# A change to a kernel

A Trainium2 kernel in raw Bass. Each change is traced through the code before it is run; then its result is given, and at the end why.

## The inputs

From the reference program:

~~~python
D_MODEL = 1024
BATCH = 1
SEQ = 512
DEPTH = 2
N_A_LAYERS = DEPTH // 2
N_B_LAYERS = DEPTH - N_A_LAYERS
SSM_GROUP = 16
SSM_GROUPS = D_MODEL // SSM_GROUP
SSM_STATE = 64
SSM_CHUNK = 128
DT_MIN = 1e-3
DT_MAX = 1e-1
HEAD_DIM = 64
N_HEADS = D_MODEL // HEAD_DIM
N_KV_HEADS = N_HEADS // 4
GQA_GROUP = N_HEADS // N_KV_HEADS
WINDOW = 128
ATTN_BLOCK = 128
ROPE_THETA = 500000.0
ROT_DIM = HEAD_DIM // 4
D_FF = 4 * D_MODEL
PLE_DIM = 256
RMS_EPS = 1e-6
NEG_INF = -1e30
RET_HEADS = 8
RET_DK = 64
RET_DV = 128
RET_CHUNK = 128
CONV_W = 1024
CONV_K = 3
MLA_HEADS = 8
MLA_NOPE = 128
MLA_ROPE = 64
MLA_DV = 128
Q_LORA = 384
KV_LORA = 256
ROPE_BASE = 10000.0
EPS = 1e-6
N_EVEN = (DEPTH + 1) // 2
N_ODD = DEPTH // 2
RET_QK = RET_HEADS * RET_DK
RET_V = RET_HEADS * RET_DV
EVEN_SPLITS = (RET_QK, RET_QK, RET_V, RET_V, CONV_W, CONV_W, CONV_W, CONV_W)
EVEN_IN = sum(EVEN_SPLITS)
EVEN_MIX = RET_V + CONV_W
MLA_QK = MLA_NOPE + MLA_ROPE
MLA_V = MLA_HEADS * MLA_DV
def setup_inputs(seed=0):
    out = dict(first_inputs(seed))
    for name, value in second_inputs(seed + 1).items():
        if name != "x":
            out[name + "_2"] = value
    return out
def setup_inputs(seed=0):
    import zlib
    import numpy as np
    out = dict(_drawn_inputs(seed))
    spreads = {}
    factors = {'norm_mix': 3.442,
     'ssm_lambda_re': 8.0,
     'kv_norm': 5.161,
     'attn_sinks': 3.323,
     'norm_ple': 8.0,
     'post_norm_2': 2.852,
     'even_conv_b_2': 8.0,
     'ret_gn_2': 5.016,
     'q_a_norm_2': 8.0,
     'kv_a_norm_2': 4.708}
    for name, (base, spread) in spreads.items():
        noise = np.random.default_rng([zlib.crc32(name.encode()), seed]).standard_normal(out[name].shape)
        drawn = base * np.exp(spread * noise) if base else spread * noise
        out[name] = __import__('jax').numpy.asarray(drawn.astype(out[name].dtype))
    for name, factor in factors.items():
        out[name] = (out[name] * factor).astype(out[name].dtype)
    return out
~~~

## The kernel

This version passes the check below. Parts that the changes do not touch are left out, as marked.

~~~python
from contextlib import ExitStack
import numpy as np
import concourse.bass as bass
from concourse import mybir
F32 = mybir.dt.float32
FR = mybir.dt.float32r
I32 = mybir.dt.int32
ALU = mybir.AluOpType
ACT = mybir.ActivationFunctionType
AX_X = mybir.AxisListType.X
P = 128
TOK = 512
D = 1024
KT = D // P
# ... lines 15 to 19 left out
GR, GH, NST = 64, 16, 64
ST = P // GH
NC = TOK // ST
# ... lines 23 to 28 left out
NB = TOK // P
RH, RDK = 8, 64
MH, MN, MR = 8, 128, 64
QL, KL = 384, 256
RING = 4
SLOTS = 4
LEAD = RING - 1
PHASES = [
    ("proj0", 2, 4), ("glu", 16, 1),
# ... lines 38 to 44 stand in the diff
_s = _g = _o = 0
for _name, _n, _k in PHASES:
    S0[_name], SEG0[_name], OUT0[_name], NSTR[_name], SEGS[_name] = _s, _g, _o, _n, _k
    _s, _g, _o = _s + _n, _g + _n * _k, _o + N_OUT.get(_name, _n * _k)
NS = _s
assert NS % RING == 0
# ... lines 51 to 57 stand in the diff
CC = {}
_c = 0
for _name, _n in [("ident", P), ("perm1", P), ("perm2", P), ("permz", P), ("ones", P),
# ... lines 61 to 70 left out
NGC = _c
# ... lines 72 to 77 left out
class Chain:
    def __init__(self, eng, sem):
        self.eng, self.sem, self.n, self.at = eng, sem, 0, None
    def now(self):
        return self.n if self.at is None else self.n + self.at[0] * self.at[1]
    def link(self, ins):
        ins.then_inc(self.sem, 1)
        self.n += 1
        self.eng.wait_ge(self.sem, self.now())
    def each(self, i, per):
        self.at, self.first = (i, per), self.n
    def done(self, count):
        assert self.n - self.first == self.at[1], (self.n - self.first, self.at[1])
        self.n, self.at = self.first + self.at[1] * count, None
def program(nc, a):
    with ExitStack() as top:
        def sem(name):
            return top.enter_context(nc.semaphore(name))
        def area(stack, name, shape, dt=F32):
            return stack.enter_context(nc.sbuf_tensor(name, shape, dt))
        ps = top.enter_context(nc.psum_tensor("ps", [P, 8, 512], F32))
        NRM, SX, SY, SZ = 4, 5, 6, 7
        raw = area(top, "raw", [P, RING, D])
        cst = area(top, "cst", [P, NCC])
        gp = area(top, "gp", [P, NGC])
        with ExitStack() as s5:
# ... lines 104 to 115 left out
            T = area(s5, "T", [P, ST * GH, GR])
            S = area(s5, "S", [P, GR, NC])
            u = area(s5, "u", [P, GR, NC])
            bB = area(s5, "bB", [P, 2, GR * GH])
# ... lines 120 to 127 left out
            blk = area(s5, "blk", [P, P])
            gch = area(s5, "gch", [P, GR])
# ... lines 130 to 136 left out
        rcos = area(main, "rcos", [P, TOK])
        rsin = area(main, "rsin", [P, TOK])
        ev = area(main, "ev", [P, 2, TOK])
        sg = area(main, "sg", [P, TOK])
        sq = area(main, "sq", [P, TOK])
        acc = area(main, "acc", [P, TOK])
        std = area(main, "std", [P, TOK])
        rstd = area(main, "rstd", [P, TOK])
        cols = area(main, "cols", [P, 64])
        X = {}
        def pair(stack, name, tiles=KT):
            X[name] = (area(stack, name + "h", [P, tiles, TOK], FR), area(stack, name + "l", [P, tiles, TOK], FR))
        pair(main, "A")
        with ExitStack() as st:
# ... lines 151 to 156 left out
            with ExitStack() as st2:
                q1 = area(st2, "q1", [P, 8, TOK])
# ... lines 159 to 165 left out
            with ExitStack() as st2:
# ... lines 167 to 171 left out
                cy = area(st2, "cy", [P, TOK])
            with ExitStack() as st2:
                ybuf = area(st2, "ybuf", [P, KT, TOK])
        with ExitStack() as st2:
# ... lines 176 to 178 left out
            rmask = area(st2, "rmask", [P, RH, P])
            xi = area(st2, "xi", [P, 4, P])
        with ExitStack() as st:
            qn = area(st, "qn", [P, MH, TOK])
            kn = area(st, "kn", [P, MH, TOK])
# ... lines 184 to 192 stand in the diff
        raw_in = [sem(f"raw_in{r}") for r in range(RING)]
        hi_ready = sem("hi_ready")
        lo_ready = sem("lo_ready")
        seg_done = sem("seg_done")
        evac = sem("evac")
        x_hi = sem("x_hi")
        x_lo = sem("x_lo")
# ... lines 200 to 205 stand in the diff
        rope_ps = sem("rope_ps")
        rope_done = sem("rope_done")
        vt_ps = sem("vt_ps")
        vt_done = sem("vt_done")
        silu_done = sem("silu_done")
        dve_ch, act_ch, pool_ch = sem("dve_ch"), sem("act_ch"), sem("pool_ch")
        in_cst, in_lam, in_bc, in_x, in_d = sem("in_cst"), sem("in_lam"), sem("in_bc"), sem("in_x"), sem("in_d")
        in_h, in_p, in_pos = sem("in_h"), sem("in_p"), sem("in_pos")
        in_y = [sem(f"in_y{sl}") for sl in range(NSL)]
        in_a1, in_rt, in_cm = sem("in_a1"), sem("in_rt"), sem("in_cm")
        fin, out_sem = sem("fin"), sem("out_sem")
        tabs, ang, sq_x, ss_x, ss_ps, std_x, u_ready = (sem(n) for n in ("tabs", "ang", "sq_x", "ss_x", "ss_ps", "std_x", "u_ready"))
        c_ready = sem("c_ready")
        u_gain, turns, w_ready = sem("u_gain"), sem("turns"), sem("w_ready")
        e_ready, e_used, et_ps, et_sb, v_ps, v_sb, vp, z_ready, zp, s_ready = (
            sem(n) for n in ("e_ready", "e_used", "et_ps", "et_sb", "v_ps", "v_sb", "vp", "z_ready", "zp", "s_ready"))
        kst_ready, t_zero, toep, g_ready, y_ps, yg_ready = (sem(n) for n in ("kst_ready", "t_zero", "toep", "g_ready", "y_ps", "yg_ready"))
        y_out = [sem("y_out0"), sem("y_out1")]
        sc_ps, sc_out, p_ready, pt_ps, pt_ready, o_ps, o_out = (sem(n) for n in ("sc_ps", "sc_out", "p_ready", "pt_ps", "pt_ready", "o_ps", "o_out"))
        rk_ps, rs_ps, rk_sb, rs_sb, rkv_ps, rpv, r_ps, r_out = (
            sem(n) for n in ("rk_ps", "rs_ps", "rk_sb", "rs_sb", "rkv_ps", "rpv", "r_ps", "r_out"))
        def C(name):
            return cst[:, CC[name]]
        def gain(name, m):
            return gp[:, GC[name].start + m:GC[name].start + m + 1]
        eps = C("eps")
        U1 = 8 * 2 * 2
# ... lines 233 to 238 stand in the diff
        @block.sync
# ... lines 240 to 252 stand in the diff
            sp.wait_ge(t_zero, 1)
            for t in range(ST):
                sp.dma_start(T[GH * (ST - 1 - t):P, GH * t:GH * (t + 1), :], kst[0:GH * (t + 1), :, :]).then_inc(toep, 16)
            sp.wait_ge(s_ready, NSL)
            sp.dma_start(ev[:, :, :], a["p"][0, :, :, :]).then_inc(in_p, 16)
            sp.dma_start(h[:, :, :], a["xfm"]).then_inc(in_h, 16)
            sp.dma_start(rcos[:, :].bitcast(I32), a["pos"].partition_broadcast(P)).then_inc(in_pos, 16)
            def back(sl):
                sp.wait_ge(y_out[sl % 2], 16 * (sl // 2 + 1))
# ... lines 262 to 264 left out
            for sl in range(NSL):
                sp.wait_ge(yg_ready, sl + 1)
                sp.dma_start(ysc[sl, :, :], yg[:, sl % 2, :]).then_inc(y_out[sl % 2], 16)
# ... lines 268 to 270 left out
            sp.dma_start(rmask[:, :, :], a["rmask"]).then_inc(in_rt, 16)
            sp.dma_start(xi[:, :, :], a["xi"]).then_inc(in_rt, 16)
            with sp.Fori(1, NS // RING) as i:
                for r in range(RING):
                    sp.wait_ge(lo_ready, RING * i + (r - RING + 1))
# ... lines 276 to 281 left out
        def _(pool):
# ... lines 283 to 288 left out
            for half in range(2):
# ... lines 290 to 292 left out
                for k in range(LEVELS):
# ... lines 294 to 301 left out
                    last = nc.gpsimd.tensor_tensor(Wsn[:, gs, m:2 * m], s3, s4, ALU.add)
# ... lines 303 to 312 left out
        def _(act):
# ... lines 314 to 339 left out
            def split_strip(t, seg, slot=None, turn=None):
                if slot is None:
                    slot, turn = t % RING, t // RING + 1
# ... lines 343 to 346 left out
            def ahead(name, l):
                t = S0[name] + l + LEAD
                if t < NS:
                    split_strip(t, SEG0[name] + SEGS[name] * l)
            def ahead_loop(name, i, j):
                t = S0[name] + j + LEAD
                split_strip(None, SEG0[name] + SEGS[name] * j + SEGS[name] * RING * i, t % RING, t // RING + 1 + i)
# ... lines 354 to 358 left out
            def high(dst, m, src, scale=None):
                if scale is None:
                    nc.scalar.activation(X[dst][0][:, m, :], src, ACT.Copy).then_inc(x_hi, 1)
                else:
                    nc.scalar.activation(X[dst][0][:, m, :], src, ACT.Copy, scale=scale).then_inc(x_hi, 1)
                xs[0] += 1
            def root(n):
                nrm[0] += 1
                act.wait_ge(nrm_ps, nrm[0])
                nc.scalar.activation(std[:, :], ps[:, NRM, :], ACT.Sqrt, bias=eps, scale=1.0 / n).then_inc(nrm_std, 1)
# ... lines 369 to 399 left out
            def mlp(layer):
                root(D)
                for kind, c in (("up", 0), ("up", 1), ("down", 0), ("up", 2), ("down", 1), ("up", 3), ("down", 2), ("down", 3)):
                    name = f"{kind}{layer}_{c}"
                    if kind == "up":
                        dst = X["AC"[c % 2]][0]
# ... lines 406 to 422 left out
            def gate(layer):
                root(D)
                for m in range(KT):
                    ahead(f"gate{layer}", m)
                    act.wait_ge(evac, OUT0[f"gate{layer}"] + m + 1)
# ... lines 428 to 438 left out
            act.wait_ge(seg_done, SEG0["kv"])
            act.wait_ge(x_lo, XT["kvq"] + 16)
            act.dma_start(rope1[:, :, :], a["rope1"]).then_inc(in_a1, 16)
            act.dma_start(msk1[:, :, :], a["msk1"]).then_inc(in_a1, 16)
# ... lines 443 to 457 stand in the diff
                asked()
                for n in range(2):
                    nc.scalar.activation(sm1[:, un % SLOTS, n, :], sm1[:, un % SLOTS, n, :], ACT.Exp, bias=cols[:, q0 + 4 + n:q0 + 5 + n],
                                         scale=float(HD) ** -0.5, accum_out=cols[:, q0 + 6 + n:q0 + 7 + n])
# ... lines 462 to 473 stand in the diff
                    m = un // 4 - 1
                    act.wait_ge(o_ps, m + 1)
# ... lines 476 to 481 stand in the diff
                nc.scalar.activation(sq[:, :], h[:, m, :], ACT.Square)
                high("B", m, h[:, m, :], gain("mlp1", m))
            for l in range(2):
                ahead("proj1", l)
# ... lines 486 to 493 left out
            nc.scalar.activation(std[:, :], sq[:, :], ACT.Sqrt, bias=eps, scale=1.0 / D).then_inc(nrm_std, 1)
            for l in range(2, 8):
                ahead("even", l)
            def value(n, dst, m):
                act.wait_ge(vt_ps, n + 1)
                nc.scalar.copy(dst[:, :, m * P:(m + 1) * P], ps[:, SZ, :].rearrange("p (n d) -> p n d", n=NB)).then_inc(vt_done, 1)
# ... lines 500 to 511 left out
            for t in range(8):
# ... lines 513 to 527 left out
                act.wait_ge(evac, E0 + 24 + 4 * t + 4)
# ... lines 529 to 531 left out
            act.wait_ge(seg_done, SEG0["eout"])
            for hh in range(RH):
                act.wait_ge(r_out, hh + 1)
                high("C", hh, sgr[:, hh, :])
            def post(name):
                for m in range(KT):
                    for l in ((2 * m, 2 * m + 1) if name == "eout" else (m,)):
                        ahead(name, l)
                    act.wait_ge(evac, OUT0[name] + m + 1)
                    answer(nc.scalar.activation(sq[:, :], (ybuf if name == "eout" else ybuf3)[:, m, :], ACT.Square))
                root(D)
            post("eout")
# ... lines 544 to 567 stand in the diff
            for l in range(NSTR["kvb"]):
                ahead("kvb", l)
# ... lines 570 to 572 left out
            def exp3(un):
                n, q0 = (un % NB + 1) * P, 8 * (un % SLOTS)
# ... lines 575 to 593 stand in the diff
        def _(pe):
            nrm = [0]
            pe.wait_ge(in_d, 48)
            pe.wait_ge(in_cst, 32)
            pe.wait_ge(ss_x, 1)
            nc.tensor.matmul(ps[:, NRM, 0:NC], blk[:, :], ssum[:, 0, :], start=True, stop=True).then_inc(ss_ps, 1)
            def second_turn(sl):
# ... lines 601 to 603 left out
                nc.tensor.matmul(ps[:, SZ, :], C("permz"), z2[:, :], start=True, stop=True).then_inc(zp, 1)
            for sl in range(NSL):
# ... lines 606 to 627 left out
                nc.tensor.matmul(ps[:, SY, :], C("permz"), vsb[:, :], start=True, stop=True).then_inc(vp, 1)
# ... lines 629 to 642 left out
            def product(slot, k, bank, xh, xl, first, last):
                w = slice(k * P, (k + 1) * P)
                out = ps[:, bank, :]
# ... lines 646 to 652 stand in the diff
                for k in range(KT):
# ... lines 654 to 660 stand in the diff
                        for j in range(RING):
                            strip(name, RING * i + j, j, x, xt, step)
                else:
                    for l in range(n):
                        strip(name, l, l, x, xt, step)
                        if l == 1:
                            between()
            def short_strip(name, l, per, k_tiles, x, xt, x0=0):
                slot = (S0[name] + l) % RING
                pe.wait_ge(lo_ready, S0[name] + l + 1)
                for q in range(per):
                    o = OUT0[name] + per * l + q
                    if o >= RING:
                        pe.wait_ge(evac, o - RING + 1)
                    for k in range(k_tiles):
                        pe.wait_ge(x_lo, xt + x0 + k + 1)
                        last = product(slot, q * k_tiles + k, o % RING, X[x][0][:, x0 + k, :], X[x][1][:, x0 + k, :], k == 0, k == k_tiles - 1)
                    last.then_inc(seg_done, 1)
            def norm(src=None, bank=NRM):
                nrm[0] += 1
                pe.wait_ge(ssq_ready, nrm[0])
                nc.tensor.matmul(ps[:, bank, :], C("ones"), acc[:, :] if src is None else src, start=True, stop=True).then_inc(nrm_ps, 1)
# ... lines 683 to 689 left out
            def partners(n, perm, src, bank):
                nc.tensor.matmul(ps[:, bank, :], C(perm), src, start=True, stop=True).then_inc(rope_ps, 1)
            def transposes(src, bank, n=NB):
                for k in range(n):
                    last = nc.tensor.transpose(ps[:, bank, k * P:(k + 1) * P], src[:, k * P:(k + 1) * P], C("ident"))
                return last
            for l in range(2):
                short_strip("proj0", l, 4, 2, "C", XT["p0"])
# ... lines 698 to 705 stand in the diff
                if j:
# ... lines 707 to 712 stand in the diff
                if un >= 2:
                    pe.wait_ge(sc_out, un - 1)
                for k in range(2):
                    n = un % 2 * 2 + k
                    last = nc.tensor.matmul(ps[:, un % 2, k * 256:(k + 1) * 256], q1[r, m, n * P:(n + 1) * P],
                                            k1[r, m // 4, n * P:(n + 2) * P], start=True, stop=True)
                last.then_inc(sc_ps, 1)
            def values1(un):
# ... lines 721 to 723 left out
                if un == 0:
                    pe.wait_ge(vt_done, 2)
                if un % 4 == 0 and m >= 2:
                    pe.wait_ge(x_lo, XT["o"] + m - 1)
                for k in range(2):
                    n = un % 2 * 2 + k
                    for kb in range(2):
# ... lines 731 to 733 left out
                        last = nc.tensor.matmul(ps[r, SX + m % 2, n * P:(n + 1) * P], v, pt1[:, un % 2, (2 * k + kb) * P:(2 * k + kb + 1) * P],
                                                start=(kb == 0 or n == 0), stop=(kb == 1))
                if un % 4 == 3:
                    last.then_inc(o_ps, 1)
            for un in range(3):
# ... lines 739 to 746 stand in the diff
                pe.wait_ge(p_ready, un + 1)
                if un >= 2:
# ... lines 749 to 755 left out
            strips("wo", "A", XT["o"])
# ... lines 757 to 759 left out
            def even(l):
# ... lines 761 to 795 left out
            def ret_keys_values(jp):
                pe.wait_ge(rk_sb, jp + 1)
                for n in range(NB - 1):
                    for b in range(2):
                        hh = 2 * jp + b
# ... lines 801 to 803 left out
            def ret_out(jp, b):
                hh, r = 2 * jp + b, slice(64 * b, 64 * b + 64)
# ... lines 806 to 827 left out
            with pe.Fori(0, 2) as i:
                for j in range(8):
                    slot, bank = (S0["eout"] + j) % RING, (OUT0["eout"] + j // 2) % RING
                    pe.wait_ge(lo_ready, S0["eout"] + j + 1 + 8 * i)
                    if j % 2 == 0:
                        pe.wait_ge(evac, OUT0["eout"] + j // 2 - RING + 1 + 4 * i)
                    x, xt = ("A", XT["conv"]) if j % 2 == 0 else ("C", XT["ret"])
                    for k in range(KT):
                        if j < 2:
                            pe.wait_ge(x_lo, xt + k + 1)
# ... lines 838 to 856 stand in the diff
                        pe.wait_ge(vt_done, 10 + m)
                        transposes(ev[:, m % 2, :], SZ).then_inc(vt_ps, 1)
            for m in range(4):
# ... lines 860 to 866 stand in the diff
                pe.wait_ge(rope_done, 19 + hh // 2 + 1)
                if un >= 2:
# ... lines 869 to 871 left out
                nc.tensor.matmul(ps[:, un % 2, 0:keys], qr[r, hh // 2, qs], kr[r, 0:keys], start=False, stop=True).then_inc(sc_ps, 1)
            def values3(un):
                hh, n = un // NB, un % NB
                pe.wait_ge(pt_ready, U1 + un + 1)
                if un == 0:
                    pe.wait_ge(vt_done, 18)
                if n == 0 and hh >= 2:
                    pe.wait_ge(o_out, hh - 1)
                for kb in range(n + 1):
                    last = nc.tensor.matmul(ps[:, SX + hh % 2, n * P:(n + 1) * P], v3[:, kb, hh * P:(hh + 1) * P], ev[:, un % 2, kb * P:(kb + 1) * P],
                                            start=(kb == 0), stop=(kb == n))
                if n == NB - 1:
                    last.then_inc(o_ps, 1)
# ... lines 885 to 890 stand in the diff
                if un >= 2:
                    pe.wait_ge(pt_ready, U1 + un - 1)
                transposes(sm3[:, un % SLOTS, :], 2 + un % 2, un % NB + 1).then_inc(pt_ps, 1)
# ... lines 894 to 900 stand in the diff
            ch = Chain(dve, dve_ch)
            V = nc.vector
            asks, given, nrm, xs = [0], [0], [0], [0]
# ... lines 904 to 1070 left out
            def ask(ins):
                ins.then_inc(to_act, 1)
                asks[0] += 1
# ... lines 1074 to 1076 left out
            def out_ready(name, o, ends=1):
                dve.wait_ge(seg_done, SEG0[name] + ends * (o + 1))
            def bank(name, o):
                return ps[:, (OUT0[name] + o) % RING, :]
            def low(dst, m, src, g=None):
                xs[0] += 1
                dve.wait_ge(x_hi, xs[0])
                hi, lo = X[dst][0][:, m, :].bitcast(F32), X[dst][1][:, m, :]
                if g is None:
                    V.tensor_tensor(lo, src, hi, ALU.subtract).then_inc(x_lo, 1)
                else:
                    V.scalar_tensor_tensor(lo, src, g, hi, ALU.mult, ALU.subtract).then_inc(x_lo, 1)
            adds = [0]
            def start_sum():
                V.memset(acc[:, :], 0.0).then_inc(acc_add, 1)
                adds[0] += 1
            def add_square(last):
# ... lines 1094 to 1106 stand in the diff
                ch.link(V.tensor_tensor(s2, part_bank, sin, ALU.mult))
                V.tensor_tensor(dst, s1, s2, ALU.add).then_inc(rope_done, 1)
            dve.wait_ge(in_p, 16)
            for k in range(2):
                low("C", k, ev[:, k, :])
            for m in range(KT):
                out_ready("proj0", m)
                V.tensor_copy(ple[:, m, :], bank("proj0", m)).then_inc(evac, 1)
                xs[0] += 1
                dve.wait_ge(x_hi, xs[0])
                V.tensor_tensor(X["A"][1][:, m, :].rearrange("p (c t) -> p c t", t=ST), yfm[:, m, :, :].rearrange("p t c -> p c t"),
                                X["A"][0][:, m, :].bitcast(F32).rearrange("p (c t) -> p c t", t=ST), ALU.subtract).then_inc(x_lo, 1)
# ... lines 1119 to 1167 left out
            def gate(layer):
                name = f"gate{layer}"
                if layer == 1:
                    ch.link(V.tensor_tensor(finpre, gp[:, GC["fin"]], gp[:, GC["pre0"]], ALU.mult))
# ... lines 1172 to 1175 left out
                def finish(m):
# ... lines 1177 to 1180 left out
                    else:
                        low("C", m, h[:, m, :], finpre[:, m:m + 1])
                        add_square(m == KT - 1)
                        last = V.tensor_tensor(acc2, acc2, cy[:, :], ALU.add)
# ... lines 1185 to 1188 left out
                for m in range(KT + 1):
# ... lines 1190 to 1193 left out
                    if m < KT:
# ... lines 1195 to 1197 left out
                        dve.wait_ge(to_act, asks[0])
            mlp(0)
            gate(0)
            root()
            dve.wait_ge(seg_done, SEG0["kv"])
# ... lines 1203 to 1211 stand in the diff
                rotate(j, kv1[:, j, :], k1[:, j, P:], ps[:, SX + j, :], rc, rs, ev[:, 0, :], ev[:, 1, :])
                dve.wait_ge(rope_done, j + 1)
            def rotate_q(m):
                rotate(2 + m, q1[:, m, :], q1[:, m, :], ps[:, SZ, :], rc, rs, ev[:, 0, :], ev[:, 1, :])
            def masked_max(un):
# ... lines 1217 to 1220 left out
                V.tensor_tensor(sm1[:, un % SLOTS, :, :], ps[:, un % 2, :].rearrange("p (n k) -> p n k", n=2), msk, ALU.add).then_inc(sc_out, 1)
# ... lines 1222 to 1225 left out
            def normed(un):
                q0 = 16 * (un % SLOTS)
                rsum, es, dn, rc_ = (cols[:, q0 + k:q0 + k + 2] for k in (6, 8, 10, 12))
                answered()
                ch.link(V.tensor_tensor(dn, rsum, es, ALU.add))
                ch.link(V.reciprocal(rc_, dn))
# ... lines 1232 to 1242 stand in the diff
                    rotate_q(un // 4 + 1)
                if un + 2 < U1:
                    if un + 2 >= SLOTS:
                        dve.wait_ge(pt_ps, un + 3 - SLOTS)
                    masked_max(un + 2)
# ... lines 1248 to 1254 stand in the diff
                out_ready("wo", m)
                V.tensor_tensor(h[:, m, :], bank("wo", m), h[:, m, :], ALU.add).then_inc(evac, 1)
                dve.wait_ge(evac, OUT0["wo"] + m + 1)
                low("B", m, h[:, m, :], gain("mlp1", m))
                add_square(m == KT - 1)
            for o in range(8):
                out_ready("proj1", o)
                V.tensor_copy(ple[:, o, :], bank("proj1", o)).then_inc(evac, 1)
# ... lines 1263 to 1266 left out
            dve.wait_ge(nrm_ps, nrm[0])
# ... lines 1268 to 1275 left out
            for m in range(KT):
                last = V.scalar_tensor_tensor(h[:, m, :], h[:, m, :], gain("fin", m), sgr[:, KT - 1, :], ALU.mult, ALU.mult)
# ... lines 1278 to 1299 left out
            def masked_scores(jp, b):
                hh = 2 * jp + b
# ... lines 1302 to 1314 left out
            def states(jp):
# ... lines 1316 to 1318 left out
                for n in range(2, NB):
                    last = V.scalar_tensor_tensor(acc[:, n * P:(n + 1) * P], acc[:, (n - 1) * P:n * P], gam,
# ... lines 1321 to 1324 left out
            def head_out(jp, b):
                hh = 2 * jp + b
# ... lines 1327 to 1331 left out
            for k in range(8):
# ... lines 1333 to 1354 left out
                dve.wait_ge(to_act, asks[0])
# ... lines 1356 to 1361 left out
            def post(name, buf, g, ends):
                start_sum()
                for m in range(KT):
                    out_ready(name, m, ends)
                    V.tensor_copy(buf[:, m, :], bank(name, m)).then_inc(evac, 1)
# ... lines 1367 to 1419 stand in the diff
            dve.wait_ge(in_cm, 16)
            def masked_max3(un):
                n, q0 = (un % NB + 1) * P, 8 * (un % SLOTS)
                dve.wait_ge(sc_ps, U1 + un + 1)
                V.tensor_tensor(sm3[:, un % SLOTS, 0:n], ps[:, un % 2, 0:n], cm[:, TOK - n:TOK], ALU.add).then_inc(sc_out, 1)
# ... lines 1425 to 1427 left out
            def normed3(un):
                n, q0 = (un % NB + 1) * P, 8 * (un % SLOTS)
                answered()
                ch.link(V.reciprocal(cols[:, q0 + 3:q0 + 4], cols[:, q0 + 2:q0 + 3]))
# ... lines 1432 to 1440 stand in the diff
                if un + 2 < U3:
                    if un + 2 >= SLOTS:
                        dve.wait_ge(pt_ps, U1 + un + 3 - SLOTS)
                    masked_max3(un + 2)
# ... lines 1445 to 1450 stand in the diff
        return nc
def constants():
# ... lines 1453 to 1491 left out
    blk = (k[:, None] // GH == k[None, :] // GH).astype(f)
# ... lines 1493 to 1495 left out
def strips_of(w, k_tiles=KT):
    K, M = w.shape
    per = KT // k_tiles
    b = w.reshape(k_tiles, P, M // P // per, per, P).transpose(2, 1, 3, 0, 4).reshape(M // P // per, P, per * k_tiles * P)
    return b if b.shape[2] == D else np.concatenate([b, np.zeros(b.shape[:2] + (D - b.shape[2],), w.dtype)], 2)
def layouts(v):
# ... lines 1502 to 1514 left out
    w["wo"] = strips_of(v["w_o"][0][hc])
    ein = strips_of(v["even_w_in_2"][0])
    w["even"] = np.concatenate([ein[:24], np.stack([ein[32:40], ein[40:48], ein[24:32], ein[48:56]], 1).reshape(32, P, D)])
    eo = v["even_w_out_2"][0]
# ... lines 1519 to 1525 stand in the diff
    kvb = v["w_kvb_2"][0].reshape(KL, MH, 2 * P)
    w["kvb"] = strips_of(np.concatenate([kvb[:, :, :P].reshape(KL, -1), kvb[:, :, P:].reshape(KL, -1)], 1), 2)
    w["oout"] = strips_of(v["odd_w_out_2"][0])
# ... lines 1529 to 1536 left out
    xt = x.reshape(NC, ST, GR, GH)[:, ::-1]
# ... lines 1538 to 1544 left out
    return consts | {
        "w": np.concatenate([w[n] for n, _, _ in PHASES]), "gp": gpack, "lam": lam, "bc": bcp, "d16": d16,
        "gch": np.tile(v["norm_mix"][0].reshape(GR, GH).T, (ST, 1)),
# ... lines 1548 to 1563 left out
~~~

## The check

Each version is built for the chip and then run in the instruction-level simulator with its race detector on. The run must end, and the outputs must be finite and agree with the reference within bounds. A version can fail by a data race, a semaphore race, a deadlock, NaN or inf, wrong values, a read of memory that it has not written, or a refusal by the build. The simulator fills memory that was never written with NaN and refuses most reads of bytes that still belong to an earlier tile.

## Change 1, to the kernel above

~~~diff
--- before.py
+++ after.py
@@ -38,7 +38,7 @@
     *[(f"{k}0_{c}", 8, 1) for k, c in (("up", 0), ("up", 1), ("down", 0), ("up", 2), ("down", 1), ("up", 3), ("down", 2), ("down", 3))],
     ("gate0", 8, 1), ("kv", 4, 1), ("q", 8, 1), ("wo", 8, 1), ("proj1", 2, 4),
     *[(f"{k}1_{c}", 8, 1) for k, c in (("up", 0), ("up", 1), ("down", 0), ("up", 2), ("down", 1), ("up", 3), ("down", 2), ("down", 3))],
-    ("gate1", 8, 1), ("even", 56, 1), ("eout", 16, 1), ("odd", 14, 1), ("qb", 6, 2), ("kvb", 4, 4), ("oout", 8, 1),
+    ("gate1", 8, 1), ("even", 56, 1), ("eout", 16, 1), ("odd", 6, 1), ("qb", 6, 2), ("kvb", 4, 4), ("mgate", 8, 1), ("oout", 8, 1),
 ]
 N_OUT = {"eout": 8}
 S0, SEG0, OUT0, NSTR, SEGS = {}, {}, {}, {}, {}
@@ -51,7 +51,7 @@
 XT = {}
 _x = 0
 for _name, _n in [("p0", 2), ("y", 8), ("mlp0", 8), ("hid0_0", 8), ("hid0_1", 8), ("hid0_2", 8), ("hid0_3", 8), ("gate0", 8),
-                  ("kvq", 16), ("p1", 2), ("o", 8), ("mlp1", 8), ("hid1_0", 8), ("hid1_1", 8), ("hid1_2", 8), ("hid1_3", 8),
+                  ("kvq", 16), ("o", 8), ("p1", 2), ("mlp1", 8), ("hid1_0", 8), ("hid1_1", 8), ("hid1_2", 8), ("hid1_3", 8),
                   ("gate1", 8), ("even", 8), ("conv", 8), ("ret", 8), ("odd", 8), ("lat", 5), ("oo", 8)]:
     XT[_name] = _x
     _x += _n
@@ -184,9 +184,12 @@
             qr = area(st, "qr", [P, 4, TOK])
             kr = area(st, "kr", [P, TOK])
             v3 = area(st, "v3", [P, NB, D])
-            sg3 = area(st, "sg3", [P, KT, TOK])
             cm = area(st, "cm", [P, TOK])
             sm3 = area(st, "sm3", [P, SLOTS, TOK])
+            with ExitStack() as st2:
+                pair(st2, "L", 5)
+            with ExitStack() as st2:
+                sg3 = area(st2, "sg3", [P, KT, TOK])
         with ExitStack() as st:
             ybuf3 = area(st, "ybuf3", [P, KT, TOK])
         ysc = nc.dram_tensor("ysc", [NSL, P, 512], F32, kind="Internal").ap()
@@ -200,6 +203,7 @@
         to_act = sem("to_act")
         to_dve = sem("to_dve")
         ssq_ready = sem("ssq_ready")
+        sq_used = sem("sq_used")
         nrm_ps = sem("nrm_ps")
         nrm_std = sem("nrm_std")
         acc_add = sem("acc_add")
@@ -233,6 +237,7 @@
         U3 = MH * NB
         MSCALE = float(MN + MR) ** -0.5
         LAT_K = {"qb": 3, "kvb": 2}
+        squares = (sq, cy)
         finpre = cols[:, 0:KT]
         acc2 = cu[:, 2:]
         block = top.enter_context(nc.Block())
@@ -240,13 +245,13 @@
         def _(sp):
             sp.dma_start(lam[:, :, :], a["lam"]).then_inc(in_lam, 16)
             sp.dma_start(cst[:, :], a["cst"]).then_inc(in_cst, 16)
+            sp.dma_start(gp[:, :], a["gp"]).then_inc(in_cst, 16)
+            sp.dma_start(bB[:, :, :], a["bc"][:, 0:2, :]).then_inc(in_bc, 16)
             sp.dma_start(u[:, :, :], a["xch"]).then_inc(in_x, 16)
-            sp.dma_start(bB[:, :, :], a["bc"][:, 0:2, :]).then_inc(in_bc, 16)
+            sp.dma_start(gch[:, :], a["gch"]).then_inc(in_d, 16)
+            sp.dma_start(blk[:, :], a["blk"]).then_inc(in_d, 16)
             sp.dma_start(bC[:, :, :], a["bc"][:, 2:4, :]).then_inc(in_bc, 16)
-            sp.dma_start(blk[:, :], a["blk"]).then_inc(in_d, 16)
-            sp.dma_start(gch[:, :], a["gch"]).then_inc(in_d, 16)
             sp.dma_start(d16[:, :, :], a["d16"]).then_inc(in_d, 16)
-            sp.dma_start(gp[:, :], a["gp"]).then_inc(in_cst, 16)
             for r in range(RING):
                 sp.dma_start(raw[:, r, :], a["w"][r, :, :]).then_inc(raw_in[r], 16)
             sp.wait_ge(kst_ready, 1)
@@ -443,15 +448,13 @@
             root(D)
             for l in range(NSTR["kv"]):
                 ahead("kv", l)
-            with act.Fori(0, 8 // RING) as i:
-                for j in range(RING):
-                    ahead_loop("q", i, j)
-            act.wait_ge(seg_done, SEG0["wo"])
-            act.dma_start(sq[:, :], a["p"][1, :, 0, :]).then_inc(in_p, 16)
-            act.dma_start(acc[:, :], a["p"][1, :, 1, :]).then_inc(in_p, 16)
+            for l in range(2):
+                ahead("q", l)
             for j in range(2):
                 act.wait_ge(vt_ps, j + 1)
                 nc.scalar.copy(v1[:, :, j * P:(j + 1) * P], ps[:, NRM, :].rearrange("p (n d) -> p n d", n=NB)).then_inc(vt_done, 1)
+            act.dma_start(sq[:, :], a["p"][1, :, 0, :]).then_inc(in_p, 16)
+            act.dma_start(acc[:, :], a["p"][1, :, 1, :]).then_inc(in_p, 16)
             def exp1(un):
                 b, q0 = un // 2 % 2, 16 * (un % SLOTS)
                 sink = gain("sink", un // 4 * 2 + b)
@@ -462,12 +465,11 @@
                 answer(nc.scalar.activation(cols[:, q0 + 8:q0 + 10], cols[:, q0 + 4:q0 + 6], ACT.Exp, bias=sink))
             exp1(0)
             exp1(1)
-            act.wait_ge(in_p, 48)
-            for k in range(2):
-                high("C", k, (sq, acc)[k][:, :])
             for un in range(U1):
                 if un + 2 < U1:
                     exp1(un + 2)
+                if un % 4 == 1 and un // 4 + 2 < NSTR["q"]:
+                    ahead("q", un // 4 + 2)
                 act.wait_ge(pt_ps, un + 1)
                 nc.scalar.copy(pt1[:, un % 2, :], ps[:, 2 + un % 2, :]).then_inc(pt_ready, 1)
                 if un % 4 == 1 and un > 4:
@@ -476,6 +478,9 @@
                     high("A", m, ps[:, SX + m % 2, :])
             act.wait_ge(o_ps, KT)
             high("A", KT - 1, ps[:, SX + (KT - 1) % 2, :])
+            act.wait_ge(in_p, 48)
+            for k in range(2):
+                high("C", k, (sq, acc)[k][:, :])
             for m in range(KT):
                 ahead("wo", m)
                 act.wait_ge(evac, OUT0["wo"] + m + 1)
@@ -544,24 +549,20 @@
             act.dma_start(cm[:, :], a["cm"]).then_inc(in_cm, 16)
             for m in range(KT):
                 asked()
-                nc.scalar.activation(sq[:, :], h[:, m, :], ACT.Square)
+                if m >= 2:
+                    act.wait_ge(sq_used, m - 1)
+                nc.scalar.activation(squares[m % 2][:, :], h[:, m, :], ACT.Square)
                 high("A", m, h[:, m, :], gain("pre1", m))
             root(D)
             O0 = OUT0["odd"]
-            for m in range(8):
-                ahead("odd", m)
-                act.wait_ge(evac, O0 + m + 1)
-                nc.scalar.activation(sg3[:, m, :], ev[:, m % 2, :], ACT.Silu).then_inc(silu_done, 1)
-            ahead("odd", 8)
+            ahead("odd", 0)
             for m in range(5):
-                ahead("odd", 9 + m)
-                act.wait_ge(evac, O0 + 9 + m + 1)
+                ahead("odd", 1 + m)
+                act.wait_ge(evac, O0 + 1 + m + 1)
+                high("L", m, kn[:, m, :], gain("qa", m) if m < 3 else gain("kva", m - 3))
                 answer(nc.scalar.activation(sq[:, :], kn[:, m, :], ACT.Square))
                 if m == 2:
                     root(QL)
-            act.wait_ge(seg_done, SEG0["qb"])
-            for m in range(5):
-                high("A", m, kn[:, m, :], gain("qa", m) if m < 3 else gain("kva", m - 3))
             for l in range(NSTR["qb"]):
                 ahead("qb", l)
             root(KL)
@@ -575,19 +576,27 @@
                 asked()
                 answer(nc.scalar.activation(sm3[:, un % SLOTS, 0:n], sm3[:, un % SLOTS, 0:n], ACT.Exp, bias=cols[:, q0 + 1:q0 + 2],
                                             scale=MSCALE, accum_out=cols[:, q0 + 2:q0 + 3]))
+            def gates(m):
+                act.wait_ge(evac, OUT0["mgate"] + m + 1)
+                nc.scalar.activation(sg3[:, m, :], sg3[:, m, :], ACT.Silu).then_inc(silu_done, 1)
             exp3(0)
             exp3(1)
             for un in range(U3):
                 n = (un % NB + 1) * P
                 if un + 2 < U3:
                     exp3(un + 2)
+                if un % NB == 1:
+                    ahead("mgate", un // NB)
                 act.wait_ge(pt_ps, U1 + un + 1)
                 nc.scalar.copy(ev[:, un % 2, 0:n], ps[:, 2 + un % 2, 0:n]).then_inc(pt_ready, 1)
+                if un % NB == 0 and un:
+                    gates(un // NB - 1)
                 if un % NB == 1 and un > NB:
                     act.wait_ge(o_out, un // NB)
-                    high("A", un // NB - 1, sg[:, :])
+                    high("C", un // NB - 1, sg[:, :])
+            gates(MH - 1)
             act.wait_ge(o_out, MH)
-            high("A", MH - 1, sg[:, :])
+            high("C", MH - 1, sg[:, :])
             post("oout")
             assert xs[0] == XT["oo"] + 8
         @block.tensor
@@ -646,7 +655,7 @@
                 nc.tensor.matmul(out, whi[:, slot, w], xh, start=first, stop=False)
                 nc.tensor.matmul(out, whi[:, slot, w], xl, start=False, stop=False)
                 return nc.tensor.matmul(out, wlo[:, slot, w], xh, start=False, stop=last)
-            def strip(name, l, j, x, xt, step=1):
+            def strip(name, l, j, x, xt, step=1, each=None):
                 slot, bank = (S0[name] + j) % RING, (OUT0[name] + j) % RING
                 pe.wait_ge(lo_ready, S0[name] + l + 1)
                 pe.wait_ge(evac, OUT0[name] + l - RING + 1)
@@ -654,7 +663,21 @@
                     if j == 0:
                         pe.wait_ge(x_lo, xt + step * k + 1)
                     last = product(slot, k, bank, X[x][0][:, k, :], X[x][1][:, k, :], k == 0, k == KT - 1)
+                    if each is not None:
+                        each(k)
                 last.then_inc(seg_done, 1)
+            def strip_part(name, l, part, x):
+                slot = (S0[name] + l) % RING
+                if part == 0:
+                    pe.wait_ge(lo_ready, S0[name] + l + 1)
+                    pe.wait_ge(evac, OUT0[name] + l)
+                for k in (2 * part, 2 * part + 1):
+                    last = product(slot, k, NRM, X[x][0][:, k, :], X[x][1][:, k, :], k == 0, k == KT - 1)
+                if part == 3:
+                    last.then_inc(seg_done, 1)
+            def add_squares(k):
+                last = nc.tensor.matmul(ps[:, NRM, :], C("ones"), squares[k % 2][:, :], start=(k == 0), stop=(k == KT - 1))
+                last.then_inc(sq_used if k < KT - 1 else nrm_ps, 1)
             def strips(name, x, xt, step=1, n=8, between=None):
                 if between is None:
                     with pe.Fori(0, n // RING) as i:
@@ -698,8 +721,8 @@
             strips("glu", "A", XT["y"], n=16)
             mlp(0)
             strips("kv", "A", XT["kvq"], 2, n=NSTR["kv"], between=norm)
-            strips("q", "C", XT["kvq"] + 1, 2)
-            pe.wait_ge(evac, OUT0["wo"])
+            strip("q", 0, 0, "C", XT["kvq"] + 1, 2)
+            pe.wait_ge(evac, OUT0["q"] + 1)
             partners(0, "perm1", kv1[:, 0, :], SX)
             partners(1, "perm1", kv1[:, 1, :], SY)
             for j in range(2):
@@ -707,6 +730,9 @@
                     pe.wait_ge(vt_done, j)
                 transposes(kv1[:, 2 + j, :], NRM).then_inc(vt_ps, 1)
             partners(2, "perm1", q1[:, 0, :], SZ)
+            pe.wait_ge(vt_done, 2)
+            for part in range(4):
+                strip_part("q", 1, part, "C")
             def scores1(un):
                 m, b, r = un // 4, un // 2 % 2, slice(64 * (un // 2 % 2), 64 * (un // 2 % 2) + 64)
                 pe.wait_ge(rope_done, 3 + m)
@@ -739,8 +765,11 @@
                 scores1(un)
             for un in range(U1):
                 m = un // 4
+                if m + 2 < KT:
+                    strip_part("q", m + 2, un % 4, "C")
                 if un % 4 == 0 and m + 1 < KT:
                     pe.wait_ge(rope_done, 3 + m)
+                    pe.wait_ge(evac, OUT0["q"] + m + 2)
                     partners(3 + m, "perm1", q1[:, m + 1, :], SZ)
                 if un + 3 < U1:
                     scores1(un + 3)
@@ -838,19 +867,18 @@
                         last = product(slot, k, bank, X[x][0][:, k, :], X[x][1][:, k, :], j % 2 == 0 and k == 0, j % 2 == 1 and k == KT - 1)
                     last.then_inc(seg_done, 1)
             norm()
-            norm()
-            strips("odd", "A", XT["odd"])
-            for l in range(8, 14):
-                strip("odd", l, l, "A", XT["odd"])
-                if l == 9:
-                    pe.wait_ge(evac, OUT0["odd"] + 9)
+            for l in range(NSTR["odd"]):
+                strip("odd", l, l, "A", XT["odd"], each=None if l else add_squares)
+                if l == 1:
+                    pe.wait_ge(evac, OUT0["odd"] + 1)
                     partners(18, "perm2", kr[:, :], SX)
-            norm()
+                if l == 4:
+                    norm()
             for l in range(NSTR["qb"]):
-                short_strip("qb", l, 2, 3, "A", XT["lat"])
+                short_strip("qb", l, 2, 3, "L", XT["lat"])
             norm()
             for l in range(NSTR["kvb"]):
-                short_strip("kvb", l, 4, 2, "A", XT["lat"], 3)
+                short_strip("kvb", l, 4, 2, "L", XT["lat"], 3)
                 if l >= 2:
                     for m in range(4 * (l - 2), 4 * (l - 1)):
                         pe.wait_ge(evac, OUT0["kvb"] + 8 + m + 1)
@@ -860,7 +888,7 @@
                 if m >= 1:
                     pe.wait_ge(rope_done, 18 + m)
                 partners(19 + m, "perm2", qr[:, m, :], SX + m % 2)
-            pe.wait_ge(evac, OUT0["oout"])
+            pe.wait_ge(evac, OUT0["mgate"])
             def scores3(un):
                 hh, n = un // NB, un % NB
                 r = slice(64 * (hh % 2), 64 * (hh % 2) + 64)
@@ -885,6 +913,7 @@
             for un in range(3):
                 scores3(un)
             for un in range(U3):
+                strip_part("mgate", un // 4, un % 4, "A")
                 if un + 3 < U3:
                     scores3(un + 3)
                 pe.wait_ge(p_ready, U1 + un + 1)
@@ -894,7 +923,7 @@
                 if un:
                     values3(un - 1)
             values3(U3 - 1)
-            strips("oout", "A", XT["oo"])
+            strips("oout", "C", XT["oo"])
             norm()
         @block.vector
         def _(dve):
@@ -1094,13 +1123,13 @@
                 dve.wait_ge(acc_add, adds[0])
                 V.tensor_tensor(acc[:, :], acc[:, :], sq[:, :], ALU.add).then_inc(ssq_ready if last else acc_add, 1)
                 adds[0] += not last
-            def root():
+            def root(dst=rstd):
                 nrm[0] += 1
                 dve.wait_ge(nrm_std, nrm[0])
-                ch.link(V.reciprocal(rstd[:, :], std[:, :]))
-            def scaled(name, o, dst, ends=1):
+                ch.link(V.reciprocal(dst[:, :], std[:, :]))
+            def scaled(name, o, dst, ends=1, at=None, by=None):
                 out_ready(name, o, ends)
-                V.tensor_tensor(dst, bank(name, o), rstd[:, :], ALU.mult).then_inc(evac, 1)
+                V.tensor_tensor(dst, bank(name, o) if at is None else ps[:, at, :], (rstd if by is None else by)[:, :], ALU.mult).then_inc(evac, 1)
             def rotate(n, src, dst, part_bank, cos, sin, s1, s2):
                 V.tensor_tensor(s1, src, cos, ALU.mult)
                 dve.wait_ge(rope_ps, n + 1)
@@ -1203,9 +1232,8 @@
             V.memset(k1[:, :, 0:P], 0.0)
             for o in range(4):
                 scaled("kv", o, kv1[:, o, :])
-            for o in range(8):
-                scaled("q", o, q1[:, o, :])
-            dve.wait_ge(evac, OUT0["wo"])
+            scaled("q", 0, q1[:, 0, :])
+            dve.wait_ge(evac, OUT0["q"] + 1)
             dve.wait_ge(in_a1, 32)
             rc, rs = rope1[:, 0, :], rope1[:, 1, :]
             for j in range(2):
@@ -1232,11 +1260,9 @@
                 V.tensor_scalar(sm1[:, un % SLOTS, 0, :], sm1[:, un % SLOTS, 0, :], rc_[:, 0:1], None, ALU.mult)
                 V.tensor_scalar(sm1[:, un % SLOTS, 1, :], sm1[:, un % SLOTS, 1, :], rc_[:, 1:2], None, ALU.mult).then_inc(p_ready, 1)
             rotate_q(0)
+            scaled("q", 1, q1[:, 1, :], at=NRM)
             masked_max(0)
             masked_max(1)
-            dve.wait_ge(in_p, 48)
-            for k in range(2):
-                low("C", k, (sq, acc)[k][:, :])
             for un in range(U1):
                 if un % 4 == 1 and un // 4 + 1 < KT:
                     dve.wait_ge(rope_done, 3 + un // 4)
@@ -1248,7 +1274,12 @@
                 normed(un)
                 if un % 4 == 1 and un > 4:
                     low("A", un // 4 - 1, ps[:, SX + (un // 4 - 1) % 2, :])
+                if un % 4 == 3 and un // 4 + 2 < KT:
+                    scaled("q", un // 4 + 2, q1[:, un // 4 + 2, :], at=NRM)
             low("A", KT - 1, ps[:, SX + (KT - 1) % 2, :])
+            dve.wait_ge(in_p, 48)
+            for k in range(2):
+                low("C", k, (sq, acc)[k][:, :])
             dve.wait_ge(x_lo, xs[0])
             start_sum()
             for m in range(KT):
@@ -1367,53 +1398,48 @@
                     answered()
                     add_square(m == KT - 1)
                 root()
-                if name == "eout":
-                    start_sum()
-                for m in range(KT):
-                    if name == "oout" and m >= 2:
-                        dve.wait_ge(fin, m - 1)
-                    ch.link(V.scalar_tensor_tensor(ev[:, m % 2, :], buf[:, m, :], gain(g, m), rstd[:, :], ALU.mult, ALU.mult))
-                    last = V.tensor_tensor(h[:, m, :], h[:, m, :], ev[:, m % 2, :], ALU.add)
-                    if name == "eout":
-                        ask(last)
-                        dve.wait_ge(to_act, asks[0])
-                        low("A", m, h[:, m, :], gain("pre1", m))
-                        add_square(m == KT - 1)
-                    else:
-                        last.then_inc(fin, 1)
+                for m in range(KT + 1):
+                    if m < KT:
+                        if m >= 2 and name == "eout":
+                            dve.wait_ge(to_act, asks[0] - 1)
+                        elif m >= 2:
+                            dve.wait_ge(fin, m - 1)
+                        ch.link(V.scalar_tensor_tensor(ev[:, m % 2, :], buf[:, m, :], gain(g, m), rstd[:, :], ALU.mult, ALU.mult))
+                        last = V.tensor_tensor(h[:, m, :], h[:, m, :], ev[:, m % 2, :], ALU.add)
+                        if name == "eout":
+                            ask(last)
+                        else:
+                            last.then_inc(fin, 1)
+                    if m and name == "eout":
+                        dve.wait_ge(to_act, asks[0] - (m < KT))
+                        low("A", m - 1, h[:, m - 1, :], gain("pre1", m - 1))
             post("eout", ybuf, "post0", 2)
             root()
-            for m in range(8):
-                if m >= 2:
-                    dve.wait_ge(silu_done, 8 + m - 1)
-                scaled("odd", m, ev[:, m % 2, :])
-            scaled("odd", 8, kr[:, :])
+            scaled("odd", 0, kr[:, :])
             start_sum()
             for m in range(5):
-                scaled("odd", 9 + m, kn[:, m, :])
+                scaled("odd", 1 + m, kn[:, m, :])
                 answered()
                 add_square(m in (2, 4))
+                low("L", m, kn[:, m, :], gain("qa", m) if m < 3 else gain("kva", m - 3))
+                if m == 1:
+                    rotate(18, kr[:, :], kr[:, :], ps[:, SX, :], rcos[:, :], rsin[:, :], ev[:, 0, :], ev[:, 1, :])
                 if m == 2:
                     dve.wait_ge(nrm_ps, nrm[0] + 1)
                     start_sum()
-            root()
-            for m in range(5):
-                low("A", m, kn[:, m, :], gain("qa", m) if m < 3 else gain("kva", m - 3))
-            dve.wait_ge(silu_done, 16)
-            rotate(18, kr[:, :], kr[:, :], ps[:, SX, :], rcos[:, :], rsin[:, :], ev[:, 0, :], ev[:, 1, :])
             dve.wait_ge(rope_done, 19)
+            root(sg)
             for o in range(12):
-                scaled("qb", o, qn[:, o, :] if o < 8 else qr[:, o - 8, :])
-            dve.wait_ge(evac, OUT0["kvb"])
-            root()
+                scaled("qb", o, qn[:, o, :] if o < 8 else qr[:, o - 8, :], by=sg)
+            root(sq)
             dve.wait_ge(x_lo, xs[0])
             for o in range(8):
-                scaled("kvb", o, kn[:, o, :])
+                scaled("kvb", o, kn[:, o, :], by=sq)
             for m in range(8):
                 if m >= 2:
                     dve.wait_ge(vt_ps, 10 + m - 1)
-                scaled("kvb", 8 + m, ev[:, m % 2, :])
-            dve.wait_ge(evac, OUT0["oout"])
+                scaled("kvb", 8 + m, ev[:, m % 2, :], by=sq)
+            dve.wait_ge(evac, OUT0["mgate"])
             for m in range(4):
                 rotate(19 + m, qr[:, m, :], qr[:, m, :], ps[:, SX + m % 2, :], rcos[:, :], rsin[:, :], sq[:, :], sg[:, :])
                 dve.wait_ge(rope_done, 20 + m)
@@ -1432,9 +1458,10 @@
                 V.tensor_scalar(sm3[:, un % SLOTS, 0:n], sm3[:, un % SLOTS, 0:n], cols[:, q0 + 3:q0 + 4], None, ALU.mult).then_inc(p_ready, 1)
             def gated(hh):
                 dve.wait_ge(o_ps, KT + hh + 1)
+                dve.wait_ge(silu_done, 8 + hh + 1)
                 V.tensor_tensor(sg[:, :], ps[:, SX + hh % 2, :], sg3[:, hh, :], ALU.mult).then_inc(o_out, 1)
                 dve.wait_ge(o_out, hh + 1)
-                low("A", hh, sg[:, :])
+                low("C", hh, sg[:, :])
             masked_max3(0)
             masked_max3(1)
             for un in range(U3):
@@ -1445,6 +1472,8 @@
                 normed3(un)
                 if un % NB == 1 and un > NB:
                     gated(un // NB - 1)
+                if un % NB == NB - 1:
+                    scaled("mgate", un // NB, sg3[:, un // NB, :], at=NRM)
             gated(MH - 1)
             post("oout", ybuf3, "post1", 1)
             assert xs[0] == XT["oo"] + 8
@@ -1519,7 +1548,8 @@
     w["eout"] = np.stack([strips_of(eo[D:]), strips_of(eo[:D])], 1).reshape(16, P, D)
     oi = v["odd_w_in_2"][0]
     kr = oi[:, QL + KL:QL + KL + MR]
-    w["odd"] = np.concatenate([strips_of(oi[:, QL + KL + MR:]), strips_of(np.concatenate([kr, kr], 1)), strips_of(oi[:, :QL + KL])])
+    w["odd"] = np.concatenate([strips_of(np.concatenate([kr, kr], 1)), strips_of(oi[:, :QL + KL])])
+    w["mgate"] = strips_of(oi[:, QL + KL + MR:])
     qb = v["w_qb_2"][0].reshape(QL, MH, MN + MR)
     qb = np.concatenate([qb[:, :, :MN].reshape(QL, -1), qb[:, :, MN:].reshape(QL, -1)], 1)
     w["qb"] = strips_of(qb, 3)
~~~

### Trace

1. The hunks, in order.
   - PHASES: `odd` goes from 14 to 6 strips and `mgate` (8) is added after `kvb`.
   - XT: `o` moves before `p1`.
   - Areas: `sg3` moves behind `sm3`, sharing bytes with the new pair `L`. Semaphore `sq_used` and `squares = (sq, cy)` are new.
   - SP: the first loads are reordered.
   - ACT: most `q` splits move into the attention loop, `p1` moves after attention, squares alternate, latents go to `L`, `gates` runs in the loop, and outputs go to `C`.
   - PE: `strip(each=)`, `strip_part` in bank NRM, and `add_squares`.
   - DVE: `root(dst)`, `scaled(at, by)`, a pipelined `post`, and `mgate` evacuated in the loop.
   - Host: the `odd` weights are split in two.

2. Strip counts. 14 = 6 + 8, so NS and `NS % RING == 0` are unchanged. Host order is kr first, then the QL+KL columns (5 strips), with the gate in `mgate`. The readers match: `scaled("odd", 0, kr)`, then `1 + m` into `kn`.

3. Does the load order matter? PE waits `in_d` 48 and `in_cst` 32, which are full counts. `bB` still precedes `bC`. Other waiters are left out.

4. First attention, NRM. Transposes of kv1 fill NRM, ACT copies them out, and PE takes `pe.wait_ge(vt_done, 2)` before `strip_part("q", 1, ...)`. Part 0 of strip l waits `evac` OUT0+l, so strip l-1 has left NRM. For l=2 (un=0) that is OUT0+2, met by `scaled("q", 1, ..., at=NRM)` before the DVE loop. For l=3 (un=4) it is OUT0+3, met at DVE un=3. For l=7 (un=20) it is OUT0+7, met at un=19.

5. Can that loop lock? At un=3 DVE waits for strip 2. PE issues its part 3 at the top of un=3, which needs `p_ready` 3 from earlier. ACT `ahead("q", 2)` at un=1 needs `seg_done` SEG0+2 (strips 0 and 1, before the loop), and `ahead("q", 3)` at un=5 needs strip 2. Splits 0, 1 and 2..7 total eight. `partners(3 + m)` waits `evac` OUT0+m+2, covering q1[m+1]. No cycle appears.

6. Is q1[:, 1] read too soon by `rotate_q(1)`? Its first multiply precedes the `rope_ps` wait. Between `scaled("q", 1)` and un=1, `normed(0)` runs linked instructions, whose waits are on later instructions of the same strict-FIFO engine. Later tiles are written at un%4==3 and rotated two units on, with `normed` between. Closed.

7. `p1`. The ACT DMAs into `sq` and `acc` now follow `vt_ps` 2, after PE's `norm` read `acc`. Attention's printed lines use neither buffer. `high("C")` follows `o_ps` KT, behind every q product on the in-order PE. ACT and DVE both produce `o` before `p1`, matching XT.

8. The pipelined `post("eout")`. At m=1 DVE issues the add for tile 1, then waits `asks[0] - 1`, so h[0] has landed before `low("A", 0)`. At m=8 the full count is required. For `ev[m % 2]`, m>=2 waits the add of m-1. No wait names a count not yet issued.

9. `add_squares`. ACT writes squares[k%2], then `high` increments `x_hi`, DVE `low` increments `x_lo`, and PE's `j == 0` branch waits `x_lo` xt+k+1 before product k and `each(k)`. ACT is strict FIFO, so the square is complete. Reuse at m=2 waits `sq_used` 1, and m=7 waits 6; seven increments come from k=0..6. k=7 increments `nrm_ps`. The accumulation in NRM interleaves with strip products in bank 0..3, a different bank, so its start does not clear the other group, as the Trainium skill's PSUM page describes zero regions per bank. PE's `nrm` does not count this norm and no `ssq_ready` is sent for it, so they agree. DVE and ACT both count it in `nrm_ps` and `nrm_std`.

10. `odd`. DVE m=2 sends `ssq_ready` and waits `nrm_ps` nrm+1. PE's norm comes after strip 4, which needs `lo_ready` (split by `ahead("odd", 1)` at ACT m=0) and `evac` O0+1. ACT m=2 then reaches `root(QL)`. No cycle. `rotate(18)` at m=1 reads kr: ACT waited `evac` O0+2 before `high`, and `answered()` returns that order to DVE. `low("L", m)` follows `high("L", m)`.

11. Norm factors. `mgate` needs the odd `rstd` late. `root(sg)` and `root(sq)` now spare it. `std` is overwritten for KL only after PE finishes qb, which needs evacuations behind `root(sg)`. `sg` and `sq` are reused in `rotate` only after `evac` OUT0["mgate"], so all kvb reads of them are over.

12. `mgate` in the loop. Part 0 of strip 0 waits all kvb evacuations, ordered after ACT read NRM for KL. Strip 0 ends at un=3; DVE evacuates it after `normed3(3)`; ACT `gates(0)` at un=4 gives `silu_done` 9; `gated(0)` at un=5 waits 9. Last: strip 7 at un=31, `gates(7)` after the loop, `gated(7)` waits 16. At un=29 `gated(6)` waits 15, from ACT un=28. DVE's `low("C", 6)` needs ACT un=29, whose `exp3(31)` was fed by `masked_max3(31)` earlier in that DVE trip. ACT calls `ahead("mgate", l)` at un=4l+1, waiting strip l-1, which ended at un=4l-1. No cycle.

13. `L` against `sg3`. The first write of `sg3` is at un=3; the last read of `L` is a kvb product, whose evacuation precedes it. Closed.

14. Does `C` overlay live buffers? Only `A` is visibly a long-lived pair; `C` is declared in left-out lines, probably in the `st` scope whose base later becomes `qn`. If `C` is first there, Ch covers `qn` and Cl covers `kn` tile for tile, 16 KiB each. The write of head hh then follows `o_ps`, after every score of head hh on PE, so the overwritten tiles are dead. Another placement could hit live `v3` or `sm3`; the printed lines do not show one.

15. `cy` and the moved `cm`. `cm` shifts 16 KiB lower (58 to 60 KiB from that base) and is loaded while `ybuf` is still read; `ybuf` and `cy` offsets are left out. Nothing printed shows an overlap. Growth is 4 KiB (88 against 84 in this scope); the total cannot be formed.

16. Forecast. Every counted wait closes, and no cycle or wrong factor was found. The riskiest new access is `high("C", ...)` during attention over possibly shared bytes; `act.wait_ge(o_out, un // NB)` closes it when tiles coincide. The residue is hidden placement, which would show as a data race. A pass is forecast.

Verdict before the run: it passes the check (chance of passing: 73 in 100).

### Result

The version failed with a data race.

~~~text
RaceCondition: Single-core race (core 0)
WRITE(ybuf3) without proper synchronization with prior op READ(Ch) which is PE instruction #7825, but this WRITE is only synchronized with PE instructions through #7822.
Prior Instruction I-10239 :  PE Matmult out=[dt.float32@ps_set+1536:[[4096, 128], [1, 512]]] in=[dt.float32r@Ch_set:[[4096, 128], [1, 512]], dt.float32r@wlo_set+1024:[[4096, 128], [1, 128]]] start_tensor_calc=False stop_tensor_calc=False tile_size=(128, 128) tile_position=(0, 0) 
Current Instruction I-13969 : DVE TensorCopy wait:S[seg_done]>=311 out=[dt.float32@ybuf3_set:[[4096, 128], [1, 512]]] in=[dt.float32@ps_set+1024:[[4096, 128], [1, 512]]]  update:S[evac]++1
~~~

## Trying a fix

The message says that the DVE copy into `ybuf3` tile 0, released by `seg_done` 311, is ordered only through PE instruction 7822, while 7825 still reads `Ch` tile 0. The copy reads bank 2, the first `oout` result; the matmul writes bank 3, so it belongs to the second strip, product 0, third matmul. `strips("oout", "C", XT["oo"])` set this off: every strip reads all eight `C` tiles, yet `post` fills `ybuf3[:, m, :]` after strip m. `ybuf3` was sound while the strips read `A`. A repair can give `ybuf3` bytes outside `C`. The place after `sm3`, already shared by `L` and `sg3`, serves: both are dead by then, and delaying all copies would jam the four result banks. No other printed buffer shows this slip.

~~~diff
--- before.py
+++ after.py
@@ -191,6 +191,6 @@
             with ExitStack() as st2:
                 sg3 = area(st2, "sg3", [P, KT, TOK])
-        with ExitStack() as st:
-            ybuf3 = area(st, "ybuf3", [P, KT, TOK])
+            with ExitStack() as st2:
+                ybuf3 = area(st2, "ybuf3", [P, KT, TOK])
         ysc = nc.dram_tensor("ysc", [NSL, P, 512], F32, kind="Internal").ap()
         raw_in = [sem(f"raw_in{r}") for r in range(RING)]
~~~

`ybuf3` starts 68 KiB into the scope and takes 16 KiB, inside the 20 KiB that `L` already claims, so the peak stays. `C` likely spans the first 32 KiB. `gated(MH - 1)` has waited `silu_done` 16 and `o_out` 8 before `post`, so `sg3` is finished; the `L` products ended earlier. The remaining risk is a placement of `C` other than the likely one, or a later fault in the final `post`. A pass is expected. Chance of passing: 88 in 100.

The patched version passed the check.

The run confirms that the third place after `sm3` is free of `C` and that no later fault shows; it was the simulator's, not a chip's. The patch cures the fault: it adds no wait, keeps the whole change, and by the printed areas leaves the scope's peak at 88 KiB. That `C` likely spans the first 32 KiB was a guess at left-out lines, and the pass does not prove that span. The bytes of `v3`, last read in `values3(U3 - 1)`, would serve as well only if `C` lies outside them, which the printed lines do not show.

## Why change 1 failed

The rule that decides the case comes from the code: a result may be copied over a byte of the operand only after the last strip that reads that byte. `out_ready` waits for the `seg_done` of strip m alone, which gives no such order before the last strip. That the bytes are shared comes from the message.

Before the change the operand was `A`, created by `pair(main, "A")` and kept in `main`, so no later scope could reuse its bytes.

A chip would be harmed too (not run): strip 4 waits `evac` OUT0+1, which is the completed m=0 copy, so strips 4 to 7 read tile 0 already overwritten on any schedule.

The trace in hindsight. Step 14 went wrong. It asked "Does `C` overlay live buffers?", placed `Ch` first in the scope whose base becomes `qn`, and tested only that scope's areas: `qn`, `kn`, `v3`, `sm3`. It never went on to `ybuf3`, which opens the next scope from the same base. On its own placement the 16 KiB of `ybuf3` cover `Ch` tile for tile.

Assumed unchecked: that `C` is free of overlays once attention ends, although the hunk keeps `C` live through all of `oout`. The printed `V.tensor_copy(buf[:, m, :], bank(name, m))` beside `strip`, which reads `X[x][0][:, k, :]` for all k, would have shown tile 0 overwritten with seven strips still to read it.

Step 16 therefore named the wrong riskiest access: the writes of `C`, where its later reads decide. The sums in step 15 (58 to 60, 88 against 84) recount correctly. Step 8 misnames one wait: at tile m, `dve.wait_ge(to_act, asks[0] - 1)` covers the add of m-2, not of m-1. That add is the last reader of `ev[m % 2]`, so the step's conclusion stands, and the patched version passes with that wait unchanged.

To carry over. When a change moves a matmul's operand from a permanent buffer to one of a released scope, check every scope that reuses those bytes while the operand is still read, including the one that holds the buffer for that matmul's own outputs. Here each strip reads all operand tiles, so no output may land on a tile before the last strip has read it.
